# A change to a kernel

A Trainium2 kernel in raw Bass. Each change is traced through the code before it is run; then its result is given, and at the end why.

## The inputs

From the reference program:

~~~python
D_MODEL = 1024
BATCH = 1
SEQ = 512
DEPTH = 1
CTX_LEN = 256
GRID_W = 64
CHUNK = 64
EPS = 1e-6
GLA_HEADS = 4
GLA_DK = 64
GLA_DV = 128
GLA_INNER = GLA_HEADS * GLA_DV
GLA_RANK = 16
GLA_GATE_NORM = 16.0
SSD_HEADS = 8
SSD_P = 64
SSD_N = 64
SSD_GROUPS = 2
SSD_INNER = SSD_HEADS * SSD_P
SSD_CONV_DIM = SSD_INNER + 2 * SSD_GROUPS * SSD_N
CONV_K = 3
D_MIX = GLA_INNER + SSD_INNER
D_FF = -(-8 * D_MODEL // (3 * 256)) * 256
PROJ_SIZES = (GLA_HEADS * GLA_DK, GLA_HEADS * GLA_DK, GLA_INNER, GLA_INNER, 2 * GLA_RANK,
              SSD_INNER, SSD_CONV_DIM, 2 * SSD_HEADS)
D_IN_PROJ = sum(PROJ_SIZES)
PROJ_SPLITS = tuple(int(s) for s in np.cumsum(PROJ_SIZES)[:-1])
DEPTH_2 = 2
N_BRANCH = 4
BRANCH_WIDTH = 256
HEAD_DIM = 64
N_HEADS = BRANCH_WIDTH // HEAD_DIM
MLA_Q_RANK = 256
MLA_KV_RANK = 128
MLA_NOPE_DIM = 64
MLA_ROPE_DIM = 32
MLA_V_DIM = BRANCH_WIDTH // N_HEADS
ROPE_BASE = 10000.0
CONV_CH = BRANCH_WIDTH
CONV_WIDTH = 31
FORGET_BIAS_INIT = 3.0
TOP_K = 2
def setup_inputs(seed=0):
    out = dict(first_inputs(seed))
    for name, value in second_inputs(seed + 1).items():
        if name != "x":
            out[name + "_2"] = value
    return out
def setup_inputs(seed=0):
    import zlib
    import numpy as np
    out = dict(_drawn_inputs(seed))
    spreads = {}
    factors = {'conv_b': 4.02,
     'gla_bg_f': 2.769,
     'gla_bg_b': 2.969,
     'b_gate_2': 8.0,
     'b_forget_2': 56.232,
     'mla_q_norm_2': 8.0,
     'mla_kv_norm_2': 8.0,
     'conv_b_2': 6.546,
     'conv_ln_g_2': 7.291,
     'conv_ln_b_2': 8.0,
     'b_router_group_2': 4.623,
     'b_router_expert_2': 6.121}
    for name, (base, spread) in spreads.items():
        noise = np.random.default_rng([zlib.crc32(name.encode()), seed]).standard_normal(out[name].shape)
        drawn = base * np.exp(spread * noise) if base else spread * noise
        out[name] = jnp.asarray(drawn.astype(out[name].dtype))
    for name, factor in factors.items():
        out[name] = (out[name] * factor).astype(out[name].dtype)
    return out
~~~

## The kernel

This version passes the check below. Parts that the changes do not touch are left out, as marked.

~~~python
from contextlib import ExitStack, contextmanager
import numpy as np
import concourse.bass as bass
from concourse import mybir
F32 = mybir.dt.float32
F32R = mybir.dt.float32r
I32 = mybir.dt.int32
U32 = mybir.dt.uint32
ALU = mybir.AluOpType
ACT = mybir.ActivationFunctionType
AX = mybir.AxisListType
P = 128
D = 1024
KD = D // P
LAT, CTX = 512, 256
LT, CT = LAT // P, CTX // P
NT = LT + CT
HB = 512
EPS_A = 1e-6
GH, GK, GV = 4, 64, 128
GR = 16
GATE_NORM = 16.0
SH, SP_, SN = 8, 64, 64
# ... lines 24 to 26 left out
ROWS, GW = LAT // 64, 64
CONV_T = 6
C_Q, C_V, C_R, C_LR, C_Z, C_X, C_DT = 0, 512, 1024, 1536, 1568, 2080, 2848
# ... lines 30 to 47 left out
def build(nc, t):
    with ExitStack() as ctx:
# ... lines 50 to 53 left out
        RING = {"chunk_free", "all_done", "set_back", "clearing", "out_done",
                "tab_zero", "tab_put", "tab_in", "ov_in", "y_fill", "xg_in0", "xg_in1", "comb_in"} | {f"chunk_in{n}" for n in range(SLOTS)}
        def S(name):
            table = ring_sems if name in RING else layer_sems if inside["now"] else block_sems
            if name not in table:
                spare = [s for n, s in block_sems.items() if n not in taken] if table is layer_sems else []
                if spare:
                    n = next(n for n in block_sems if n not in taken)
                    taken.add(n)
                    table[name] = block_sems[n]
                else:
                    table[name] = ctx.enter_context(nc.semaphore(name if table is not layer_sems else "layer_" + name))
            return table[name]
# ... lines 67 to 73 left out
        ps = ctx.enter_context(nc.psum_tensor("banks", [P, 8, HB], F32))
        x_res = sb("x_res", [P, LT, D])
        def large(suffix, dt, held):
            return [held.enter_context(nc.sbuf_tensor(n + suffix, shape, dt)) for n, shape in (
                ("hT", [P, KD, LAT + CTX]),
                ("ring", [P, SLOTS, KD, HB]),
                ("arena", [P, ARENA]))]
        with ExitStack() as place:
            hT, ring, arena = large("", F32, place)
# ... lines 83 to 88 left out
        ones = sb("ones", [P, P])
# ... lines 90 to 93 left out
        one_c = sb("one_c", [P, 1])
# ... lines 95 to 97 left out
        def cut(at, *shape, of=None):
            of = arena if of is None else of
# ... lines 100 to 117 left out
        def mm(out, pairs):
            pairs = list(pairs)
            for i, (l, r) in enumerate(pairs):
                last = nc.tensor.matmul(out, l, r, start=(i == 0), stop=(i == len(pairs) - 1))
            return last
# ... lines 123 to 130 left out
        def slot(n):
            return ring[:, n % SLOTS, :, :]
        def mm3(out, terms, start, stop):
            terms = list(terms)
            for i, (lh, ll, rh, rl) in enumerate(terms):
# ... lines 136 to 139 left out
        def hi_unit(s):
            b = 4 * (s % 2)
            return hT_r[:, b:b + 4, LAT:LAT + CTX]
        def hi_cols(s, row, c0, w):
            r = 4 * (s % 2) + 2 * row + c0 // CTX
            return hT_r[:, r, LAT + c0 % CTX:LAT + c0 % CTX + w] if w <= CTX else hT_r[:, r:r + w // CTX, LAT:LAT + CTX]
        def unit_of(chunks, n, q):
            return chunks[:, n % SLOTS, 2 * q:2 * q + 2, :].rearrange("p k (c n) -> p (k c) n", n=CTX)
        def slot_lo(n):
            return ring_r[:, n % SLOTS, :, :]
        def split_hi(act, n, q, it, s):
            if q == 0:
                landed(act, n, it)
            act.wait_ge(S("unit_used"), s[0] + 1)
            nc.scalar.activation(hi_unit(s[1]), unit_of(ring, n, q), ACT.Copy).then_inc(S("unit_hi"), 1)
        def split_lo(dve, n, q, s):
            dve.wait_ge(S("unit_hi"), s[0] + 1)
            nc.vector.tensor_tensor(unit_of(ring_r, n, q), unit_of(ring, n, q), hi_unit(s[1]).bitcast(F32), ALU.subtract).then_inc(S("unit_lo"), 1)
        def parts_hi(act, name, hi, src):
            for h, x in zip(hi, src):
                nc.scalar.activation(h, x, ACT.Copy).then_inc(S(name + "_hi"), 1)
        def parts_lo(dve, name, hi, src, lo, at=0):
            for i, (h, x, l) in enumerate(zip(hi, src, lo)):
                dve.wait_ge(S(name + "_hi"), at + i + 1)
                nc.vector.tensor_tensor(l, x, h.bitcast(F32), ALU.subtract).then_inc(S(name + "_lo"), 1)
        def load(sp, n, it, halves):
            sp.wait_ge(S("chunk_free"), n + 1 + SLOTS * it)
            for dst, src in halves:
                sp.dma_start(dst, src).then_inc(S(f"chunk_in{n % SLOTS}"), 16)
        def landed(pe, n, it):
            pe.wait_ge(S(f"chunk_in{n % SLOTS}"), 32 * (n // SLOTS + 1) + 32 * it)
        def wsplit(n, src, width):
            v = src.rearrange("(k p) n -> p k n", p=P)
            s = slot(n)
            h = KD // 2
            return [(s[:, 0:h, 0:width], v[:, 0:h, :]), (s[:, h:KD, 0:width], v[:, h:KD, :])]
        def A(at, *shape):
            return cut(at, *shape)[0]
        def A_r(at, *shape):
            return cut(at, *shape, of=arena_r)[0]
        post_row = A(0, 2, D)
        mod_row = A(2048, 6 * D)
        mod_bias = A(8192, 6 * D)
        x_hat = A(14336, NT, D)
        x_ctx = A(20480, CT, D)
        mod_tmp = A(22528, P)
        gain_tmp = A(22656, P)
        convw_tmp = A(22784, P)
        c_silu = A(22928, KD, 2)
        post_gain = A(22944, 2, D)
        qk = A(2048, NT, 512)
        v_gla = A(5120, NT, 512)
        r_silu = A(8192, LT, 512)
        z_silu = A(10240, LT, 512)
        g_log = A(12288, NT, 512)
        dt_sp = A(15360, NT, 16)
        dt_a = A(15456, NT, 16)
        a_neg = A(15552, 16)
        d_skip = A(15568, SH)
        img = A(15616, CONV_T, ROWS + 2, GW + 2)
# ... lines 200 to 209 stand in the diff
        g_half = A(21504, 256)
        g_dist = A(21760, 256)
        g_eq = A(22016, 256)
        g_ek = A(22272, 256)
        g_q = A(22528, 256)
        g_k = A(22784, 256)
        g_kT = A(23040, 2, P)
        g_qz = A(23296, GH, P)
        g_att = A(23808, GH, P)
        g_s = A(24320, 2, P)
        g_sd = A(24576, 2, P)
        g_ecol = A(24832, 2)
        def flat(mem, at, *shape):
            v = mem[:, at:at + int(np.prod(shape))]
            return v if len(shape) == 1 else v.rearrange("p (a b) -> p a b", a=shape[0])
        hT_end = hT[:, CONV_T:KD, :].rearrange("p k n -> p (k n)")
        hT_front = hT[:, 0:CONV_T, :].rearrange("p k n -> p (k n)")
        lent = ring[:, LENT % SLOTS, :, :].rearrange("p k n -> p (k n)")
        s_cz = flat(hT_end, 0, SG, LAT)
        s_scm = flat(hT_end, 1024, SG, P)
        s_st = flat(hT_end, 1280, 256)
        y_ssd = flat(hT_front, 0, LT, 512)
        s_w = flat(hT_front, 2048, SH, P)
        s_au = flat(hT_front, 3072, SH, P)
        s_xdt = flat(hT_front, 4096, 512)
        s_sc = lent[:, 0:1024].rearrange("p (a b c) -> p a b c", a=LT, b=SG)
        s_l = flat(lent, 1024, SH, P)
        s_xw = flat(lent, 2048, 512)
        s_y = flat(lent, 2560, 512)
        s_sm = flat(lent, 3072, 64)
        o_mix = A(4096, LT, D)
        sq = A(21504, 2048)
        norm_rows = A(23552, 640)
        y_out = A(8192, LT, D)
        hid = A(2048, FT, LAT)
        ffn_sil = A(13312, 2, HB)
        f_out = A(18432, LT, D)
        xf_hat = A(14336, LT, D)
        up_x_hi = [A_r(18432 + LAT * k, LAT) for k in range(KD)]
        hT_lat = [hT[:, k, 0:LAT] for k in range(KD)]
        hT_lo = [hT_r[:, k, 0:LAT] for k in range(KD)]
# ... lines 251 to 253 left out
        gains_c = cols[:, 96:118]
        convw_c = cols[:, 118:172]
        def consts_pool(pool):
            g = nc.gpsimd
            for dst, v in ((ident, 0.0), (u_le, 1.0), (u_ge, 1.0), (u_lt, 1.0), (n_ge, -1.0), (ones, 1.0),
                           (nones, -1.0), (causal, 0.0), (eps_a, EPS_A), (eps_b, EPS_B), (one_c, 1.0),
                           (half_pi, 1.5707963267948966)):
                g.memset(dst[:, :], v)
# ... lines 262 to 271 left out
        def mod_sp(sp):
            w = t["w_mod"][0]
            for it, u in rounds(sp, 12, SLOTS):
                load(sp, N_MOD + u, it, wsplit(N_MOD + u, w[:, bass.ds(it * (SLOTS * HB) + u * HB, HB)], HB))
        def mod_act(act):
# ... lines 277 to 288 left out
            nc.scalar.activation(c_silu, ps[:, 5, 0:16].rearrange("p (r k) -> p k r", r=2), ACT.Silu).then_inc(S("cond_silu"), 1)
            act.wait_ge(S("mod_free"), SLOTS + 12)
            act.dma_start(mod_tmp[0:96, :], mod_row[0:2, :].rearrange("r (k p) -> r k p", p=P)).then_inc(S("mod_turned"), 16)
        def mod_pe(pe):
            pe.sem_inc(S("chunk_free"), SLOTS)
# ... lines 294 to 297 left out
            for it, u in rounds(pe, 12, SLOTS):
                landed(pe, N_MOD + u, it)
                pe.wait_ge(S("mod_free"), it * SLOTS + u + 1)
                mm(ps[0:2, u, :], [(c_silu[:, k, :], slot(N_MOD + u)[:, k, :]) for k in range(KD)]).then_inc(S("mod_acc"), 1)
                pe.drain().then_inc(S("chunk_free"), 1)
# ... lines 303 to 308 left out
            for i in range(4):
                last = nc.tensor.matmul(ps[:, i, :], ones[0:1, :], post_gain[0:1, i // 2, (i % 2) * HB:(i % 2 + 1) * HB],
                                        start=True, stop=True)
            last.then_inc(S("post_acc"), 1)
        def mod_dve(dve):
# ... lines 314 to 316 left out
            for it, u in rounds(dve, 12, SLOTS):
                dve.wait_ge(S("mod_acc"), it * SLOTS + u + 2)
                at = bass.ds(it * (SLOTS * HB) + u * HB, HB)
                V.tensor_tensor(mod_row[0:2, at], ps[0:2, u, :], mod_bias[0:2, at], ALU.add).then_inc(S("mod_free"), 1)
            dve.drain()
            for i, chunk in enumerate((2, 5)):
                V.tensor_tensor(post_gain[0:1, i, :], post_gain[0:1, i, :], mod_row[0:1, chunk * D:(chunk + 1) * D], ALU.mult)
# ... lines 324 to 329 left out
            for r, chunk, g in ((0, 1, 0), (1, 1, 0), (0, 4, 8)):
                at = 48 * r + 8 * chunk
                V.scalar_tensor_tensor(cols[:, at:at + 8], cols[:, at:at + 8], 1.0, gains_c[:, g:g + 8], ALU.add, ALU.mult)
            dve.wait_ge(S("post_acc"), 1)
            for i in range(4):
                V.tensor_copy(post_row[:, i // 2, (i % 2) * HB:(i % 2 + 1) * HB], ps[:, i, :])
        def rms_act(act, name, rows, junk):
            n = len(rows)
            for i, row in enumerate(rows):
                nc.scalar.activation(junk, row, ACT.Square, accum_out=stat[:, i:i + 1])
                act.drain()
            nc.scalar.activation(stat[:, 8:8 + n], stat[:, 0:n], ACT.Sqrt, bias=eps_a[:, :], scale=1.0 / D).then_inc(S(name + "_rms"), 1)
        def rms_dve(dve, name, rows, dst):
            n = len(rows)
            V = nc.vector
            dve.wait_ge(S(name + "_rms"), 1)
            V.reciprocal(stat[:, 16:16 + n], stat[:, 8:8 + n])
            dve.drain()
            for i, row in enumerate(rows):
                V.tensor_scalar(dst[:, i, :], row, stat[:, 16 + i:17 + i], None, ALU.mult).then_inc(S(name + "_hat"), 1)
        def turn_pe(pe, name, src, tiles, need, bank0=0, nk=KD):
            pe.wait_ge(S(need), tiles)
            g = 0
            for k in range(nk):
                for t0 in range(0, tiles, 4):
                    if g >= 2:
                        pe.wait_ge(S(name + "_free"), g - 1)
                    for i in range(t0, min(t0 + 4, tiles)):
                        last = nc.tensor.transpose(ps[:, bank0 + g % 2, (i - t0) * P:(i - t0 + 1) * P],
                                                   src[:, i, k * P:(k + 1) * P], ident[:, :])
                    last.then_inc(S(name + "_acc"), 1)
                    g += 1
        def turn_act(act, name, tiles, write, bank0=0, nk=KD):
            g = 0
            for k in range(nk):
                for t0 in range(0, tiles, 4):
                    w = (min(t0 + 4, tiles) - t0) * P
                    act.wait_ge(S(name + "_acc"), g + 1)
                    write(k, t0, w, ps[:, bank0 + g % 2, 0:w]).then_inc(S(name + "_free"), 1)
                    g += 1
        def modulated(chunk):
            def write(k, t0, w, src):
                r = 48 if t0 >= LT else 0
                return nc.scalar.activation(hT[:, k, t0 * P:t0 * P + w], src, ACT.Identity,
                                            scale=cols[:, r + 8 * (chunk + 1) + k:r + 8 * (chunk + 1) + k + 1],
                                            bias=cols[:, r + 8 * chunk + k:r + 8 * chunk + k + 1])
# ... lines 376 to 519 stand in the diff
                        V.tensor_scalar(lat, src, wcol, None, ALU.mult)
                    else:
                        V.scalar_tensor_tensor(lat, src, wcol, lat, ALU.mult, ALU.add)
                    dve.drain()
                for dx in range(3):
# ... lines 525 to 535 stand in the diff
            for i in range(NT):
                if i >= 2:
                    pe.wait_ge(S("xb_free"), i - 1)
                b = 2 * (i % 2)
                for k in range(4):
                    nc.tensor.transpose(ps[:, b, k * P:(k + 1) * P], xbc[:, k, tok_of(i)], ident[:, :])
                nc.tensor.transpose(ps[:, b + 1, 0:P], xbc[:, 4, tok_of(i)], ident[:, :]).then_inc(S("xb_acc"), 1)
            pe.wait_ge(S("cz_full"), 1)
            for i in range(LT):
                if i >= 2:
                    pe.wait_ge(S("sc_free"), i - 1)
                for g in range(SG):
                    last = mm(ps[:, 4 + i % 2, g * P:(g + 1) * P], [(xbc[:, 4, tok_of(i)], s_cz[:, g, tok_of(i)])])
                last.then_inc(S("sc_acc"), 1)
        def ssd_prep_act(act):
            A_ = nc.scalar.activation
            for i in range(NT):
                act.wait_ge(S("xb_acc"), i + 1)
                b = 2 * (i % 2)
                A_(xb_tok[:, i, 0:512], ps[:, b, :], ACT.Copy)
                A_(xb_tok[:, i, 512:640], ps[:, b + 1, 0:P], ACT.Copy).then_inc(S("xb_free"), 1)
            for i in range(LT):
                act.wait_ge(S("sc_acc"), i + 1)
                A_(s_sc[:, i, :, :], ps[:, 4 + i % 2, 0:256].rearrange("p (a b) -> p a b", a=SG), ACT.Copy).then_inc(S("sc_free"), 1)
        def ssd_prep_dve(dve):
            V = nc.vector
            V.memset(s_cz, 0.0)
            dve.drain()
            V.tensor_copy(s_cz[0:64, 0, :], xbc[0:64, 5, 0:LAT])
            V.tensor_copy(s_cz[64:128, 1, :], xbc[64:128, 5, 0:LAT])
            dve.drain().then_inc(S("cz_full"), 1)
        def heads(v, n, w):
            return v[:, :, None].to_broadcast([P, n, w])
        def scan_pe(pe):
            m = 0
            for n, (d, i) in enumerate(SCAN):
                lat = i < LT
                m += lat
                g = g_log[:, i, 256 * d:256 * (d + 1)]
                mm(ps[:, 0, 0:256], [(up_to[d][:, :], g)])
                mm(ps[:, 0, 256:512], [(ones[:, :], g)])
                for j in range(2):
                    last = mm(ps[:, 7, j:j + 1], [(g[:, j * P:(j + 1) * P], ones[:, 0:1])])
                last.then_inc(S("gla_cum"), 1)
                a = dt_a[:, i, SH * d:SH * (d + 1)]
                if lat:
                    pe.wait_ge(S("ssd_au"), m)
                    for b in range(2):
                        mm(ps[:, 4 + b, :], [(ones[:, :], s_au[:, 4 * b:4 * (b + 1), :].rearrange("p a b -> p (a b)"))])
                mm(ps[:, 3, 0:8], [(up_to[d][:, :], a)])
                mm(ps[:, 3, 8:16], [(ones[:, :], a)]).then_inc(S("ssd_cum"), 1)
                pe.wait_ge(S("gla_qk"), n + 1)
                if lat:
# ... lines 589 to 592 left out
                for j in range(2):
                    last = mm(ps[:, 2, 256 * j:256 * (j + 1)], [(g_k[:, j * P:(j + 1) * P], v_gla[:, i, 256 * j:256 * (j + 1)])])
                last.then_inc(S("gla_kv"), 1)
                pe.wait_ge(S("ssd_xw"), n + 1)
                mm(ps[:, 6, :], [(xb_tok[:, i, 512:640], s_xw)]).then_inc(S("ssd_bx"), 1)
                if not lat:
                    continue
                pe.wait_ge(S("gla_kq"), m)
                for h in range(GH):
                    last = mm(ps[:, 0, h * P:(h + 1) * P], [(g_kT[:, h // 2, :], g_qz[:, h, :])])
                last.then_inc(S("gla_att"), 1)
                pe.wait_ge(S("ssd_w"), m)
                for h in range(SH):
                    mm(ps[:, 4, 64 * h:64 * (h + 1)], [(s_w[:, h, :], s_xdt[:, 64 * h:64 * (h + 1)])])
                for g in range(SG):
                    last = mm(ps[:, 5, 256 * g:256 * (g + 1)], [(s_cz[:, g, tok_of(i)], s_st)])
                last.then_inc(S("ssd_y"), 1)
                pe.wait_ge(S("gla_attm"), m)
                for h in range(GH):
                    last = mm(ps[:, 1, h * P:(h + 1) * P], [(g_att[:, h, :], v_gla[:, i, h * GV:(h + 1) * GV]),
                                                           (g_qz[:, h, :], g_sd[:, h // 2, :])])
                last.then_inc(S("gla_out"), 1)
        def scan_act(act):
            A_ = nc.scalar.activation
            m = 0
            for n, (d, i) in enumerate(SCAN):
                lat = i < LT
                m += lat
# ... lines 621 to 623 left out
                A_(g_half, ps[:, 0, 256:512], ACT.Copy, scale=0.5)
                A_(g_ecol, ps[:, 7, 0:2], ACT.Exp, scale=0.5 / GATE_NORM).then_inc(S("gla_half"), 1)
# ... lines 626 to 628 left out
                A_(s_sm[:, 0:16], ps[:, 3, 0:16], ACT.Copy)
                act.drain()
                A_(s_sm[:, 16:24], s_sm[:, 0:8], ACT.Exp)
                A_(s_sm[:, 32:40], s_sm[:, 8:16], ACT.Exp).then_inc(S("ssd_small"), 1)
                act.wait_ge(S("gla_dist"), n + 1)
                A_(g_eq, g_dist, ACT.Exp, scale=1.0 / GATE_NORM)
                A_(g_ek, g_dist, ACT.Exp, scale=-1.0 / GATE_NORM).then_inc(S("gla_exp"), 1)
                act.wait_ge(S("ssd_wd"), n + 1)
                A_(s_sm[:, 24:32], s_sm[:, 24:32], ACT.Exp).then_inc(S("ssd_wexp"), 1)
                if not lat:
                    continue
                act.wait_ge(S("ssd_seg"), m)
                A_(s_l, s_l, ACT.Exp).then_inc(S("ssd_l"), 1)
                act.wait_ge(S("gla_turn"), m)
                A_(g_kT, ps[:, 7, 0:256].rearrange("p (a b) -> p a b", a=2), ACT.Copy)
                for e in range(2):
                    r = slice(64 * e, 64 * (e + 1))
                    last = A_(g_qz[r, e::2, :], ps[r, 7, 256:512].rearrange("p (a b) -> p a b", a=2), ACT.Copy)
                last.then_inc(S("gla_kq"), 1)
        def scan_dve(dve):
# ... lines 649 to 651 left out
            for n, (d, i) in enumerate(SCAN):
                lat = i < LT
                m += lat
# ... lines 655 to 658 left out
                dt = dt_sp[:, i, SH * d:SH * (d + 1)]
                xs = xb_tok[:, i, 0:512].rearrange("p (h k) -> p h k", h=SH)
                if lat:
                    V.tensor_tensor(s_au, up_to[d][:, None, :].to_broadcast([P, SH, P]),
                                    heads(dt_a[:, i, SH * d:SH * (d + 1)], SH, P), ALU.mult).then_inc(S("ssd_au"), 1)
                dve.wait_ge(S("gla_half"), n + 1)
                V.tensor_tensor(g_dist, ps[:, 0, 0:256], g_half, ALU.subtract).then_inc(S("gla_dist"), 1)
# ... lines 666 to 668 left out
                V.tensor_tensor(s_sm[:, 24:32], s_sm[:, 8:16], s_sm[:, 0:8], ALU.subtract).then_inc(S("ssd_wd"), 1)
                if lat:
                    V.tensor_tensor(s_l, ps[:, 4:6, :].rearrange("p a (h k) -> p (a h) k", k=P), heads(s_sm[:, 0:8], SH, P), ALU.subtract)
# ... lines 672 to 674 left out
                if lat:
                    V.scalar_tensor_tensor(g_q, qk[:, i, 0:256], GK ** -0.5, g_eq, ALU.mult, ALU.mult)
                V.tensor_tensor(g_k, qk[:, i, 256:512], g_ek, ALU.mult)
# ... lines 678 to 681 left out
                V.tensor_tensor(s_xw.rearrange("p (h k) -> p h k", h=SH), xs, heads(s_sm[:, 24:32], SH, 64), ALU.mult).then_inc(S("ssd_xw"), 1)
                if lat:
                    V.tensor_tensor(s_xdt.rearrange("p (h k) -> p h k", h=SH), xs, heads(dt, SH, 64), ALU.mult)
                    V.tensor_tensor(s_scm, s_sc[:, i, :, :], up_to[d][:, None, :].to_broadcast([P, SG, P]), ALU.mult)
                    dve.drain()
                    dve.wait_ge(S("ssd_l"), m)
                    for g in range(SG):
                        last = V.tensor_tensor(s_w[:, 4 * g:4 * (g + 1), :], s_l[:, 4 * g:4 * (g + 1), :],
                                               s_scm[:, g:g + 1, :].to_broadcast([P, 4, P]), ALU.mult)
                    last.then_inc(S("ssd_w"), 1)
                    dve.wait_ge(S("gla_att"), m)
                    V.tensor_tensor(g_att, ps[:, 0, :].rearrange("p (h k) -> p h k", h=GH),
                                    up_to[d][:, None, :].to_broadcast([P, GH, P]), ALU.mult).then_inc(S("gla_attm"), 1)
                    dve.wait_ge(S("ssd_y"), m)
                    V.tensor_tensor(s_y.rearrange("p (h k) -> p h k", h=SH), ps[:, 5, :].rearrange("p (h k) -> p h k", h=SH),
                                    heads(s_sm[:, 16:24], SH, 64), ALU.mult)
# ... lines 698 to 705 left out
                for g in range(SG):
                    r = slice(64 * g, 64 * (g + 1))
                    st = s_st[r, :].rearrange("p (h k) -> p h k", h=4)
                    V.tensor_tensor(st, st, s_sm[r, 32 + 4 * g:36 + 4 * g][:, :, None].to_broadcast([64, 4, 64]), ALU.mult)
# ... lines 710 to 764 left out
        def merge_act(act):
# ... lines 766 to 769 left out
            nc.scalar.activation(stat[:, 40:48], stat[:, 16:24], ACT.Sqrt, bias=eps_a[:, :], scale=1.0 / 256).then_inc(S("merge_rms"), 1)
# ... lines 771 to 776 left out
        def out_pe(pe):
            pe.drain().then_inc(S("chunk_free"), 1)
            turn_pe(pe, "o_turn", o_mix, LT, "merged")
            pe.wait_ge(S("o_turn_free"), KD)
            for j in range(2):
# ... lines 782 to 788 left out
                pe.drain().then_inc(S("chunk_free"), 1)
# ... lines 790 to 817 left out
        def up_pe(pe):
            pe.wait_ge(S("ffn_turn_free"), KD)
            pe.sem_inc(S("unit_used"), 2)
            pe.wait_ge(S("up_x_lo"), KD)
            for it, u in rounds(pe, UP, SLOTS):
                n, r = up_chunk(it, u)
                for q in range(4):
                    pe.wait_ge(S("unit_lo"), it * (4 * SLOTS) + 4 * u + q + 1)
                    for f in range(2):
# ... lines 827 to 829 left out
                        for m in range(2):
                            c0 = 256 * m + P * f
# ... lines 832 to 838 left out
                pe.drain().then_inc(S("chunk_free"), 1)
        def up_unit(it, u, q):
            return it * (4 * SLOTS) + 4 * u + q, q
        def up_act(act):
            parts_hi(act, "up_x", up_x_hi, hT_lat)
            split_hi(act, N_GU, 0, 0, (0, 0))
            for it, u in rounds(act, UP, SLOTS):
# ... lines 846 to 850 left out
                for f in range(2):
# ... lines 852 to 854 left out
                    nc.scalar.activation(ffn_sil[:, f, :], ps[:, 4 * (u % 2) + 2 * f, :], ACT.Silu).then_inc(S("ffn_silu"), 1)
        def up_dve(dve):
# ... lines 857 to 859 left out
            for it, u in rounds(dve, UP, SLOTS):
# ... lines 861 to 865 left out
                for f in range(2):
                    g = it * (2 * SLOTS) + 2 * u + f
                    dve.wait_ge(S("ffn_silu"), g + 1)
                    dst = hid[:, bass.ds(g, 1), :].rearrange("p a b -> p (a b)") if not isinstance(it, int) else hid[:, g, :]
                    nc.vector.tensor_tensor(dst, ffn_sil[:, f, :], ps[:, 4 * (u % 2) + 2 * f + 1, :], ALU.mult).then_inc(S("ffn_free"), 1)
# ... lines 871 to 879 left out
        def down_pe(pe):
            for k in range(FT):
# ... lines 882 to 888 left out
                if f == 1:
                    pe.drain().then_inc(S("chunk_free"), 1)
# ... lines 891 to 1080 left out
        def mla_pe(pe, R):
# ... lines 1082 to 1085 left out
            pe.wait_ge(S("x_turn_free"), KD)
            landed(pe, N_Z0, R)
            for i in range(LT):
                mm(ps[:, 2 + i, 0:420], [(hT[:, k, tok_of(i)], slot(N_Z0)[:, k, 0:420]) for k in range(KD)]).then_inc(S("z0_acc"), 1)
            pe.drain().then_inc(S("chunk_free"), 1)
# ... lines 1091 to 1093 left out
            for i in range(LT):
                mm(ps[:, 2 + i, 0:384], [(cq_t[:, k, tok_of(i)], slot(N_UQ)[:, k, 0:384]) for k in range(2)]).then_inc(S("uq_acc"), 1)
            for i in range(LT):
                pe.wait_ge(S("uq_free"), i + 1)
                mm(ps[:, 2 + i, :], [(ckv_t[:, tok_of(i)], slot(N_UQ)[:, 2, :])]).then_inc(S("uq_acc"), 1)
            pe.drain().then_inc(S("chunk_free"), 1)
            pe.wait_ge(S("roped"), 1)
            for g in range(2 * H2):
                src = (q_raw, k_raw)[g % 2]
# ... lines 1103 to 1108 left out
        def mla_act(act):
# ... lines 1110 to 1120 left out
            A_(stat[:, 12:16], stat[:, 4:8], ACT.Sqrt, bias=eps_b[:, :], scale=1.0 / 128).then_inc(S("z0_rms"), 1)
# ... lines 1122 to 1126 left out
            A_(stat[:, 32:48], f_tmp[:, :, :].rearrange("p a b -> p (a b)"), ACT.Ln, bias=one_c[:, :]).then_inc(S("f_ln"), 1)
            act.wait_ge(S("c2_full"), 1)
            def scaled(k, t0, w, src):
                dst = cq_t[:, k, :] if k < 2 else ckv_t
# ... lines 1131 to 1133 left out
            for i in range(LT):
                act.wait_ge(S("uq_acc"), i + 1)
                A_(q_raw[:, i, :, :], ps[:, 2 + i, 0:384].rearrange("p (h d) -> p h d", h=H2), ACT.Copy).then_inc(S("uq_free"), 1)
# ... lines 1137 to 1143 left out
            for g in range(2 * H2):
                act.wait_ge(S("mqk_acc"), g + 1)
                A_((mq_t, mk_t)[g % 2][0:MD, g // 2, :], ps[0:MD, 6 + g % 2, :], ACT.Copy).then_inc(S("mqk_free"), 1)
        def mla_dve(dve):
# ... lines 1148 to 1153 left out
            V.tensor_tensor(f_log[:, :, :], z0[:, :, 416:420], f_bias[:, None, :].to_broadcast([P, LT, H2]), ALU.add).then_inc(S("f_biased"), 1)
# ... lines 1155 to 1201 left out
        def soft_pe(pe, nm, q, k, v, p, pt, row=None):
# ... lines 1203 to 1232 left out
        def soft_act(act, nm, p, pt, scale, branch):
            def turned(u):
# ... lines 1235 to 1238 left out
                nc.scalar.activation(pt[h % 2][:, 0:i + 1, tok_of(i)], ps[:, 2 + u % 2, 0:(i + 1) * P].rearrange("p (a b) -> p a b", b=P),
                                     ACT.Copy).then_inc(S(nm + "_ptc"), 1)
# ... lines 1241 to 1254 left out
        def soft_dve(dve, nm, p, scale):
            V = nc.vector
            for u in range(UNITS):
# ... lines 1258 to 1262 left out
                V.tensor_scalar(stat[:, c:c + 1], stat[:, 4 + c:5 + c], -scale, None, ALU.mult).then_inc(S(nm + "_max"), 1)
# ... lines 1264 to 1268 left out
        def pj_pe(pe, R):
            pe.sem_inc(S("unit_used"), 2)
            for c, (n, tiles) in enumerate(pj_jobs):
# ... lines 1272 to 1289 left out
                pe.drain().then_inc(S("chunk_free"), 1)
# ... lines 1291 to 1376 left out
        def conv_dve(dve):
# ... lines 1378 to 1387 left out
            V.tensor_tensor(c_acc, c_acc, c_rs[:, None, :].to_broadcast([P, 2, LAT]), ALU.mult).then_inc(S("cv_hat"), 1)
        def conv_act(act):
            act.wait_ge(S("cv_var"), 1)
            nc.scalar.activation(c_rs, ps[:, 5, :], ACT.Sqrt, bias=eps_b[:, :], scale=1.0 / 256).then_inc(S("cv_std"), 1)
# ... lines 1392 to 1397 left out
        def sb_pe(pe):
            def logits(u):
# ... lines 1400 to 1402 left out
                nc.tensor.matmul(ps[:, u % 2, q0:LAT], s_k[:, h // 2, tok_of(k)], s_q[:, h, q0:LAT], start=True, stop=True).then_inc(S("sb_z"), 1)
# ... lines 1404 to 1428 left out
        def sb_act(act):
            A_ = nc.scalar.activation
            for u in range(UNITS + 1):
                if u < UNITS:
# ... lines 1433 to 1441 left out
                    A_(tt, tt, ACT.Ln, bias=one_c[:, :]).then_inc(S("sb_ln"), 1)
                if u:
                    h, k, q0 = sb_unit(u - 1)
                    act.wait_ge(S("sb_min"), u)
                    A_(sb_a[:, k, q0:LAT], sb_a[:, k, q0:LAT], ACT.Exp).then_inc(S("sb_exp"), 1)
# ... lines 1447 to 1476 left out
        def fsum_pe(pe):
            pe.wait_ge(S("ucum_full"), 1)
            pe.wait_ge(S("cv_full"), 1)
            mm(ps[:, 4, :], [(ones[:, :], c_acc[:, k, :]) for k in range(2)]).then_inc(S("cv_mean"), 1)
            for h in range(H2):
                if h == 2:
                    pe.wait_ge(S("cv_sq"), 1)
                    mm(ps[:, 5, :], [(ones[:, :], c_sq[:, k, :]) for k in range(2)]).then_inc(S("cv_var"), 1)
# ... lines 1485 to 1490 left out
        def gate_sp(sp, lay, R):
            w = at_layer("w_in_2", lay).rearrange("a (k p) n -> p (a k) n", p=P)
            for j in range(8):
                n, c0 = N_GT + j, 2468 + j * HB
                load(sp, n, R, [(slot(n)[:, 0:4, :], w[:, 0:4, c0:c0 + HB]), (slot(n)[:, 4:8, :], w[:, 4:8, c0:c0 + HB])])
            wo = at_layer("w_o_2", lay).rearrange("a (k p) n -> p (a k) n", p=P)
            for j in range(2):
                n, c0 = N_WO + j, j * HB
                load(sp, n, R, [(slot(n)[:, 0:4, :], wo[:, 0:4, c0:c0 + HB]), (slot(n)[:, 4:8, :], wo[:, 4:8, c0:c0 + HB])])
        def gate_pe(pe, R):
            pe.wait_ge(S("wbr_in"), 4 * 16)
            for j in range(8):
                br, half = divmod(j, 2)
                n = N_GT + j
                for q in range(4):
# ... lines 1506 to 1508 left out
                    for d in range(4):
# ... lines 1510 to 1514 left out
                        if q == 3:
                            c0 = half * HB + d * P
                            mm(ps[:, 4 + d, :], [(w_br[:, br, k, c0:c0 + P], yT[:, br, k, :]) for k in range(2)]).then_inc(S("gt_acc"), 1)
# ... lines 1518 to 1520 left out
                pe.drain().then_inc(S("chunk_free"), 1)
            pe.wait_ge(S("gt_free"), 32)
            for j in range(2):
# ... lines 1524 to 1536 left out
                pe.drain().then_inc(S("chunk_free"), 1)
# ... lines 1538 to 1548 left out
        def gate_act(act, lay, R):
# ... lines 1550 to 1559 left out
            for j in range(8):
                gate_run(j, split, merged_part)
                for d in range(4):
# ... lines 1563 to 1567 left out
                    nc.scalar.activation(gate_s[:, g % 2, :], ps[:, d, :], ACT.Sigmoid, bias=c2[:, col:col + 1]).then_inc(S("gt_sig"), 1)
# ... lines 1569 to 1571 left out
        def gate_dve(dve):
# ... lines 1573 to 1579 left out
            for j in range(8):
                gate_run(j, split, merged_part)
                for d in range(4):
                    g = 4 * j + d
                    dst = merged[:, 4 * (j % 2) + d, :]
# ... lines 1585 to 1604 left out
        def ln_act(act, which):
            act.wait_ge(S(which + "_var"), 1)
            nc.scalar.activation(stat[:, 0:LT], mv[:, :, 1], ACT.Sqrt, bias=eps_b[:, :]).then_inc(S(which + "_std"), 1)
# ... lines 1608 to 1626 left out
        def route_act(act, lay):
# ... lines 1628 to 1636 left out
            A_(gex, gex, ACT.Exp).then_inc(S("lg_exp"), 1)
            act.wait_ge(S("e_diff"), 1)
            A_(e_w[:, 1, :], e_w[:, 1, :], ACT.Exp).then_inc(S("e_exp"), 1)
        def route_pe(pe):
            pe.sem_inc(S("m_ready"), LT)
            turn_pe(pe, "m_turn", x_res, LT, "m_ready")
            pe.wait_ge(S("m_turn_free"), KD)
# ... lines 1644 to 1650 left out
            mm(ps[:, 3, 128:160], [(ones[:, :], ohs[:, j, :]) for j in range(LT)]).then_inc(S("rank_acc"), 1)
        def route_dve(dve):
# ... lines 1653 to 1666 left out
            V.tensor_tensor(gex, lg[:, :, 0:4], gmx[:, :, 0:1].to_broadcast([P, LT, 4]), ALU.subtract).then_inc(S("lg_shift"), 1)
# ... lines 1668 to 1685 left out
            V.tensor_tensor(e_w[:, 1, :], emx[:, :, 1], emx[:, :, 0], ALU.subtract).then_inc(S("e_diff"), 1)
# ... lines 1687 to 1790 left out
        def experts_sp(sp, lay, R):
# ... lines 1792 to 1805 left out
            with sp.If(n_over > 0):
                sp.wait_ge(S("chunk_free"), N_B + B_CHUNKS + SLOTS + SLOTS * R)
                sp.sem_inc(S("ov_dn"), 1)
                with sp.Fori(0, OVER, 1) as k:
                    e = lay * NE + sp.value_load(ove_i[0:1, bass.ds(k, 1)], min_val=0, max_val=NE - 1)
                    sp.wait_ge(S("ov_dn"), k + 1)
                    for dst, src in gu_halves(0, w[0][bass.ds(e, 1)], w[1][bass.ds(e, 1)]) + dn_halves(1, w[2][bass.ds(e, 1)]):
                        sp.dma_start(dst, src).then_inc(S("ov_w"), 16)
# ... lines 1814 to 1821 left out
        def experts_pe(pe, lay, R):
# ... lines 1823 to 1837 left out
            def up(b, c, n, it):
# ... lines 1839 to 1841 left out
                gate_up(c, slot(j)).then_inc(S("ex_gu"), 1)
                pe.drain().then_inc(S("chunk_free"), 1)
            def down(b, c, n, it):
# ... lines 1845 to 1850 left out
                pe.drain().then_inc(S("chunk_free"), 1)
# ... lines 1852 to 1865 left out
            with overflows(pe):
                pe.wait_ge(S("ex_yb"), NE + 2)
                with pe.Fori(0, OVER, 1) as k:
# ... lines 1869 to 1872 left out
                    gate_up(0, slot(0)).then_inc(S("ov_gu"), 1)
# ... lines 1874 to 2220 left out
~~~

## The check

Each version is built for the chip and then run in the instruction-level simulator with its race detector on. The run must end, and the outputs must be finite and agree with the reference within bounds. A version can fail by a data race, a semaphore race, a deadlock, NaN or inf, wrong values, a read of memory that it has not written, or a refusal by the build. The simulator fills memory that was never written with NaN and refuses most reads of bytes that still belong to an earlier tile.

## Change 1, to the kernel above

~~~diff
--- before.py
+++ after.py
@@ -200,10 +200,11 @@
         line = A(15616 + 3960, CONV_T, CTX + 2)
         lr_t = A(15616 + 3960 + 1548, 2, LAT + CTX)
         gate_w = A(22660, 2, 256)
-        gate_b = A(23172, 512)
-        dt_b = A(23684, 16)
+        dt_b = A(24980, 16)
         sp_t1 = A(23700, 512)
         sp_t2 = A(24212, 512)
+        conv_lat = [A(23172, LAT)] + [img[:, k, :, :].rearrange("p a b -> p (a b)")[:, 0:LAT] for k in range(CONV_T - 1)]
+        conv_ctx = [A(24724, CTX)] + [line[:, k, 0:CTX] for k in range(CONV_T - 1)]
         xbc = hT[:, 0:CONV_T, :]
         xb_tok = A(15616, NT, 640)
         y_gla = A(19456, LT, 512)
@@ -376,144 +377,127 @@
             return write
         pre_rows = [x_res[:, i, :] for i in range(LT)] + [x_ctx[:, i, :] for i in range(CT)]
         N_IN = 12
-        row_jobs = ([(0, i, 256 if i >= LT else 0, 256 if i >= LT else 512) for i in range(NT)]
-                    + [(1, i, 0, 512) for i in range(NT)] + [(2, i, 0, 512) for i in range(LT)]
-                    + [(3, i, 0, 512) for i in range(LT)])
-        col_jobs = [(4, k, 128) for k in range(4)] + [(5, k, 128) for k in range(2)]
+        row_jobs = ([(2, i, 256 if i >= LT else 0, 256 if i >= LT else 512) for i in range(NT)]
+                    + [(3, i, 0, 512) for i in range(NT)] + [(4, i, 0, 512) for i in range(LT)]
+                    + [(5, i, 0, 512) for i in range(LT)])
+        col_jobs = [(0, k) for k in range(4)] + [(1, k) for k in range(2)]
         tok_of = lambda i: slice(i * P, (i + 1) * P)
         strips = ((0, LAT), (LAT, CTX))
+        def logit_at(r):
+            return r // 2 if r % 2 and r // 2 < NT else None
         def proj_sp(sp):
             w = t["w_in"][0]
-            for j, c0 in enumerate((C_Q, C_V, C_R, C_Z, C_X)):
-                load(sp, N_IN + j, 0, wsplit(N_IN + j, w[:, c0:c0 + HB], HB))
-            n = N_IN + 5
+            load(sp, N_IN, 0, wsplit(N_IN, w[:, C_X:C_X + HB], HB))
+            n = N_IN + 1
             load(sp, n, 0, [
                 (slot(n)[:, :, 0:272], w[:, C_X + HB:C_DT + 16].rearrange("(k p) n -> p k n", p=P)),
                 (slot(n)[:, :, 272:304], w[:, C_LR:C_LR + 32].rearrange("(k p) n -> p k n", p=P))])
+            for j, c0 in enumerate((C_Q, C_V, C_R, C_Z)):
+                load(sp, n + 1 + j, 0, wsplit(n + 1 + j, w[:, c0:c0 + HB], HB))
         def proj_pe(pe):
-            g, chunk = 0, -1
+            g, chunk = 0, 0
             def bank():
                 if g >= 4:
                     pe.wait_ge(S("proj_free"), g - 3)
                 return g % 4
-            for c, i, c0, w in row_jobs:
-                if c != chunk:
-                    if chunk >= 0:
-                        pe.drain().then_inc(S("chunk_free"), 1)
-                    landed(pe, N_IN + c, 0)
-                    chunk = c
-                mm(ps[:, bank(), 0:w], [(hT[:, k, tok_of(i)], slot(N_IN + c)[:, k, c0:c0 + w]) for k in range(KD)]).then_inc(S("proj_acc"), 1)
-                g += 1
-            for c, k0, w in col_jobs:
+            def next_chunk(c):
+                nonlocal chunk
                 if c != chunk:
                     pe.drain().then_inc(S("chunk_free"), 1)
                     landed(pe, N_IN + c, 0)
                     chunk = c
+            landed(pe, N_IN, 0)
+            for c, k0 in col_jobs:
+                next_chunk(c)
                 for s0, sw in strips:
                     mm(ps[:, bank(), 0:sw], [(slot(N_IN + c)[:, k, k0 * P:(k0 + 1) * P], hT[:, k, s0:s0 + sw]) for k in range(KD)]).then_inc(S("proj_acc"), 1)
                     g += 1
+            w = slot(N_IN + 1)
             for d in range(2):
                 for s0, sw in strips:
-                    mm(ps[0:GR, bank(), 0:sw], [(slot(N_IN + 5)[:, k, 272 + GR * d:272 + GR * (d + 1)], hT[:, k, s0:s0 + sw]) for k in range(KD)]).then_inc(S("proj_acc"), 1)
+                    mm(ps[0:GR, bank(), 0:sw], [(w[:, k, 272 + GR * d:272 + GR * (d + 1)], hT[:, k, s0:s0 + sw]) for k in range(KD)]).then_inc(S("proj_acc"), 1)
                     g += 1
             pe.wait_ge(S("gate_in"), 8 * 16)
             for i in range(NT):
-                mm(ps[:, bank(), 0:16], [(hT[:, k, tok_of(i)], slot(N_IN + 5)[:, k, 256:272]) for k in range(KD)]
+                mm(ps[:, bank(), 0:16], [(hT[:, k, tok_of(i)], w[:, k, 256:272]) for k in range(KD)]
                    + [(ones[0:1, :], dt_b[0:1, :])]).then_inc(S("proj_acc"), 1)
                 g += 1
-            pe.wait_ge(S("proj_free"), g)
-            for i in range(NT):
-                if i >= 2:
-                    pe.wait_ge(S("logit_free"), i - 1)
+            gate_inputs = g
+            for r, (c, i, c0, wd) in enumerate(row_jobs):
+                next_chunk(c)
+                mm(ps[:, bank(), 0:wd], [(hT[:, k, tok_of(i)], slot(N_IN + c)[:, k, c0:c0 + wd]) for k in range(KD)]).then_inc(S("proj_acc"), 1)
+                g += 1
+                j = logit_at(r)
+                if j is None:
+                    continue
+                if j == 0:
+                    pe.wait_ge(S("proj_free"), gate_inputs)
+                if j >= 2:
+                    pe.wait_ge(S("logit_free"), j - 1)
                 for d in range(2):
-                    last = mm(ps[:, 4 + i % 2, 256 * d:256 * (d + 1)],
-                              [(lr_t[0:GR, d, tok_of(i)], gate_w[0:GR, d, :]), (ones[0:1, :], gate_b[0:1, 256 * d:256 * (d + 1)])])
+                    last = mm(ps[:, 4 + j % 2, 256 * d:256 * (d + 1)],
+                              [(lr_t[0:GR + 1, d, tok_of(j)], gate_w[0:GR + 1, d, :])])
                 last.then_inc(S("logit_acc"), 1)
         def proj_act(act):
+            A_ = nc.scalar.activation
             for d, n in enumerate(("f", "b")):
                 act.dma_start(gate_w[0:GR, d, :], t["gla_wg_" + n][0]).then_inc(S("gate_in"), 16)
-                act.dma_start(gate_b[0:1, 256 * d:256 * (d + 1)], t["gla_bg_" + n]).then_inc(S("gate_in"), 16)
+                act.dma_start(gate_w[GR:GR + 1, d, :], t["gla_bg_" + n]).then_inc(S("gate_in"), 16)
                 act.dma_start(dt_b[0:1, SH * d:SH * (d + 1)], t["dt_bias_" + n]).then_inc(S("gate_in"), 16)
                 act.dma_start(a_neg[:, SH * d:SH * (d + 1)], t["a_log_" + n].broadcast_to([P, SH])).then_inc(S("gate_in"), 16)
             act.dma_start(d_skip, t["d_skip"].broadcast_to([P, SH])).then_inc(S("skip_in"), 16)
             g = 0
             act.wait_ge(S("img_zero"), 1)
-            dsts = [qk, v_gla, r_silu, z_silu]
-            for c, i, c0, w in row_jobs:
+            def copy(dst, src, f=ACT.Copy):
+                nonlocal g
                 act.wait_ge(S("proj_acc"), g + 1)
-                nc.scalar.activation(dsts[c][:, i, c0:c0 + w], ps[:, g % 4, 0:w], ACT.Silu if c in (2, 3) else ACT.Copy).then_inc(S("proj_free"), 1)
+                A_(dst, src(ps[:, g % 4, :]), f).then_inc(S("proj_free"), 1)
                 g += 1
             for k in range(CONV_T):
-                act.wait_ge(S("proj_acc"), g + 1)
-                nc.scalar.activation(img[:, k, 1:ROWS + 1, 1:GW + 1], ps[:, g % 4, :].rearrange("p (a b) -> p a b", b=GW), ACT.Copy).then_inc(S("proj_free"), 1)
-                g += 1
-                act.wait_ge(S("proj_acc"), g + 1)
-                nc.scalar.activation(line[:, k, 1:CTX + 1], ps[:, g % 4, 0:CTX], ACT.Copy).then_inc(S("proj_free"), 1)
-                g += 1
+                copy(img[:, k, 1:ROWS + 1, 1:GW + 1], lambda b: b.rearrange("p (a b) -> p a b", b=GW))
+                copy(line[:, k, 1:CTX + 1], lambda b: b[:, 0:CTX])
             act.drain().then_inc(S("img_full"), 1)
             for d in range(2):
                 for s0, sw in strips:
-                    act.wait_ge(S("proj_acc"), g + 1)
-                    nc.scalar.activation(lr_t[0:GR, d, s0:s0 + sw], ps[0:GR, g % 4, 0:sw], ACT.Copy).then_inc(S("proj_free"), 1)
-                    g += 1
+                    copy(lr_t[0:GR, d, s0:s0 + sw], lambda b: b[0:GR, 0:sw])
             for i in range(NT):
-                act.wait_ge(S("proj_acc"), g + 1)
-                nc.scalar.activation(dt_sp[:, i, :], ps[:, g % 4, 0:16], ACT.Copy).then_inc(S("proj_free"), 1)
-                g += 1
-            for i in range(NT):
-                act.wait_ge(S("logit_acc"), i + 1)
-                if i:
-                    act.wait_ge(S("logit_free"), i)
-                nc.scalar.activation(sp_t1, ps[:, 4 + i % 2, :], ACT.Abs)
-                act.drain()
-                nc.scalar.activation(sp_t1, sp_t1, ACT.Exp, scale=-1.0)
-                act.drain()
-                nc.scalar.activation(sp_t2, sp_t1, ACT.Ln, bias=one_c[:, :]).then_inc(S("logit_log"), 1)
-            act.wait_ge(S("gate_in"), 8 * 16)
-            act.drain()
-            nc.scalar.activation(sp_t1[:, 0:96], dt_sp.rearrange("p a b -> p (a b)"), ACT.Abs)
-            act.drain()
-            nc.scalar.activation(sp_t1[:, 0:96], sp_t1[:, 0:96], ACT.Exp, scale=-1.0)
-            nc.scalar.activation(a_neg, a_neg, ACT.Exp)
-            act.drain()
-            nc.scalar.activation(sp_t1[:, 96:192], sp_t1[:, 0:96], ACT.Ln, bias=one_c[:, :]).then_inc(S("dt_log"), 1)
+                copy(dt_sp[:, i, :], lambda b: b[:, 0:16])
+            dsts = {2: qk, 3: v_gla, 4: r_silu, 5: z_silu}
+            for r, (c, i, c0, w) in enumerate(row_jobs):
+                copy(dsts[c][:, i, c0:c0 + w], lambda b: b[:, 0:w], ACT.Silu if c in (4, 5) else ACT.Copy)
+                j = logit_at(r)
+                if j is not None:
+                    act.wait_ge(S("logit_acc"), j + 1)
+                    if j:
+                        act.wait_ge(S("logit_free"), j)
+                    A_(sp_t1, ps[:, 4 + j % 2, :], ACT.Abs)
+                    act.drain()
+                    A_(sp_t1, sp_t1, ACT.Exp, scale=-1.0)
+                    act.drain()
+                    A_(sp_t2, sp_t1, ACT.Ln, bias=one_c[:, :]).then_inc(S("logit_log"), 1)
+                if r == 2 * NT:
+                    act.wait_ge(S("gate_in"), 8 * 16)
+                    act.drain()
+                    A_(sp_t1[:, 0:96], dt_sp.rearrange("p a b -> p (a b)"), ACT.Abs)
+                    act.drain()
+                    A_(sp_t1[:, 0:96], sp_t1[:, 0:96], ACT.Exp, scale=-1.0)
+                    A_(a_neg, a_neg, ACT.Exp)
+                    act.drain()
+                    A_(sp_t1[:, 96:192], sp_t1[:, 0:96], ACT.Ln, bias=one_c[:, :]).then_inc(S("dt_log"), 1)
             for k in range(CONV_T):
                 act.wait_ge(S("conv_acc"), k + 1)
-                nc.scalar.activation(xbc[:, k, :], xbc[:, k, :], ACT.Silu, bias=gains_c[:, 16 + k:17 + k])
+                A_(xbc[:, k, 0:LAT], conv_lat[k], ACT.Silu, bias=gains_c[:, 16 + k:17 + k])
+                A_(xbc[:, k, LAT:LAT + CTX], conv_ctx[k], ACT.Silu, bias=gains_c[:, 16 + k:17 + k])
         def proj_pool(pool):
             nc.gpsimd.memset(img, 0.0)
+            nc.gpsimd.memset(lr_t[0:GR + 1, :, :], 1.0)
             nc.gpsimd.memset(line, 0.0).then_inc(S("img_zero"), 1)
         def proj_dve(dve):
             V = nc.vector
-            for i in range(NT):
-                dve.wait_ge(S("logit_log"), i + 1)
-                V.scalar_tensor_tensor(g_log[:, i, :], ps[:, 4 + i % 2, :], 0.0, sp_t2, ALU.min, ALU.subtract).then_inc(S("logit_free"), 1)
-            dve.drain()
-            flat = dt_sp.rearrange("p a b -> p (a b)")
-            dve.wait_ge(S("dt_log"), 1)
-            V.tensor_scalar(sp_t2[:, 0:96], sp_t1[:, 0:96], 1.0, None, ALU.add)
-            dve.drain()
-            V.tensor_scalar(sp_t2[:, 0:96], sp_t2[:, 0:96], -1.0, 1e-30, ALU.add, ALU.max)
-            dve.drain()
-            V.reciprocal(sp_t2[:, 0:96], sp_t2[:, 0:96])
-            dve.drain()
-            V.tensor_tensor(sp_t2[:, 0:96], sp_t2[:, 0:96], sp_t1[:, 0:96], ALU.mult)
-            V.tensor_tensor(sp_t2[:, 96:192], sp_t1[:, 0:96], sp_t1[:, 0:96], ALU.mult)
-            dve.drain()
-            V.tensor_tensor(sp_t2[:, 0:96], sp_t2[:, 0:96], sp_t1[:, 96:192], ALU.mult)
-            V.tensor_tensor(sp_t2[:, 96:192], sp_t1[:, 0:96], sp_t2[:, 96:192], ALU.subtract)
-            dve.drain()
-            V.tensor_tensor(sp_t2[:, 0:96], sp_t2[:, 0:96], sp_t2[:, 96:192], ALU.max)
-            dve.drain()
-            V.scalar_tensor_tensor(flat, flat, 0.0, sp_t2[:, 0:96], ALU.max, ALU.add)
-            dve.drain()
-            V.scalar_tensor_tensor(dt_a, dt_sp, -1.0, a_neg[:, None, :].to_broadcast([P, NT, 16]), ALU.mult, ALU.mult)
             dve.wait_ge(S("img_full"), 1)
-            pairs = [(dy, dx) for dy in range(3) for dx in range(3)]
             for k in range(CONV_T):
-                lat = xbc[:, k, 0:LAT].rearrange("p (a b) -> p a b", b=GW)
-                ctxl = xbc[:, k, LAT:LAT + CTX]
-                for n, (dy, dx) in enumerate(pairs):
+                lat = conv_lat[k].rearrange("p (a b) -> p a b", b=GW)
+                for n, (dy, dx) in enumerate((dy, dx) for dy in range(3) for dx in range(3)):
                     wcol = convw_c[:, 6 * (3 * dy + dx) + k:6 * (3 * dy + dx) + k + 1]
                     src = img[:, k, dy:dy + ROWS, dx:dx + GW]
                     if n == 0:
@@ -525,11 +509,33 @@
                     wcol = convw_c[:, 6 * (3 + dx) + k:6 * (3 + dx) + k + 1]
                     src = line[:, k, dx:dx + CTX]
                     if dx == 0:
-                        V.tensor_scalar(ctxl, src, wcol, None, ALU.mult)
+                        V.tensor_scalar(conv_ctx[k], src, wcol, None, ALU.mult)
                     else:
-                        V.scalar_tensor_tensor(ctxl, src, wcol, ctxl, ALU.mult, ALU.add)
+                        V.scalar_tensor_tensor(conv_ctx[k], src, wcol, conv_ctx[k], ALU.mult, ALU.add)
                     done = dve.drain()
                 done.then_inc(S("conv_acc"), 1)
+                dve.wait_ge(S("logit_log"), k + 1)
+                V.scalar_tensor_tensor(g_log[:, k, :], ps[:, 4 + k % 2, :], 0.0, sp_t2, ALU.min, ALU.subtract).then_inc(S("logit_free"), 1)
+            dve.drain()
+            flat = dt_sp.rearrange("p a b -> p (a b)")
+            dve.wait_ge(S("dt_log"), 1)
+            V.tensor_scalar(sp_t2[:, 0:96], sp_t1[:, 0:96], 1.0, None, ALU.add)
+            dve.drain()
+            V.tensor_scalar(sp_t2[:, 0:96], sp_t2[:, 0:96], -1.0, 1e-30, ALU.add, ALU.max)
+            dve.drain()
+            V.reciprocal(sp_t2[:, 0:96], sp_t2[:, 0:96])
+            dve.drain()
+            V.tensor_tensor(sp_t2[:, 0:96], sp_t2[:, 0:96], sp_t1[:, 0:96], ALU.mult)
+            V.tensor_tensor(sp_t2[:, 96:192], sp_t1[:, 0:96], sp_t1[:, 0:96], ALU.mult)
+            dve.drain()
+            V.tensor_tensor(sp_t2[:, 0:96], sp_t2[:, 0:96], sp_t1[:, 96:192], ALU.mult)
+            V.tensor_tensor(sp_t2[:, 96:192], sp_t1[:, 0:96], sp_t2[:, 96:192], ALU.subtract)
+            dve.drain()
+            V.tensor_tensor(sp_t2[:, 0:96], sp_t2[:, 0:96], sp_t2[:, 96:192], ALU.max)
+            dve.drain()
+            V.scalar_tensor_tensor(flat, flat, 0.0, sp_t2[:, 0:96], ALU.max, ALU.add)
+            dve.drain()
+            V.scalar_tensor_tensor(dt_a, dt_sp, -1.0, a_neg[:, None, :].to_broadcast([P, NT, 16]), ALU.mult, ALU.mult)
         SCAN = [(0, 4), (0, 5), (0, 0), (0, 1), (0, 2), (0, 3), (1, 5), (1, 4), (1, 3), (1, 2), (1, 1), (1, 0)]
         up_to = (u_le, u_ge)
         def ssd_prep_pe(pe):
~~~

### Trace

**Step 1. Hunks in order.**
- Layout: `gate_b` goes. `dt_b` moves from 23684 to 24980. New `conv_lat` and `conv_ctx` cover 23172, 24724 and the planes of `img` and `line`.
- Jobs: conv columns become chunks 0 and 1; q, v, r, z become 2 to 5. `logit_at` is new.
- `proj_sp`: load order changes to match.
- `proj_pe`: columns, low rank and dt come first, then rows with logits interleaved (banks 0-3, and 4/5). The bias is folded into a 17-row contraction.
- `proj_act`: same order through `copy`; the bias DMA goes to `gate_w[GR:GR+1]`; Silu now reads the conv buffers.
- `proj_pool`: a memset of `lr_t` rows 0-16 to 1.0.
- `proj_dve`: convolution first, with one logit per `k`, then the dt arithmetic.

**Step 2. Arena addresses.** `img` is 6·10·66 = 3960, so 15616 to 19576. `line` is 1548, to 21124. `lr_t` is 1536, to 22660. `gate_w` is 512, to 23172. `conv_lat[0]` runs 23172 to 23684, `sp_t1` 23700 to 24212, `sp_t2` to 24724, `conv_ctx[0]` to 24980, `dt_b` to 24996. These are disjoint. Does 24996 fit in `ARENA`? The furthest printed view is `post_gain`, 22944 + 2048 = 24992, four words short of 24996. The value of `ARENA` is in a left-out line, so the printed code neither proves nor refutes the last four words. This stays a residual risk.

**Step 3. Chunks.** `proj_sp` loads `N_IN` (C_X), `N_IN + 1` (two DMAs: 272 columns, then 32 at 272:304), then four more. Each load has two DMAs, so `landed`'s 32 per use holds. In `proj_pe`, `chunk` starts at 0 with `landed(pe, N_IN, 0)`; `next_chunk` releases at 0→1, 1→2, 2→3, 3→4 and 4→5, five increments. The old code also gave five. The sixth release stays with `out_pe`'s opening drain, so slots and counts agree. Columns 256:272 are dt and 272:304 low rank, read before the move to chunk 2.

**Step 4. `proj_acc` and `proj_free`.** PE: 6·2 = 12 column groups, 4 low rank, 6 dt, so `gate_inputs` = 22; then 6+6+4+4 = 20 rows, 42 in all. ACT copies image then line for each of six, then four, six and twenty, in the same order. At g = 4, bank 0 waits for `proj_free` ≥ 1; at g = 24, bank 0 waits for 21, which is copy 20's release; at g = 41, bank 1 waits for 38. `copy` takes `ps[:, g % 4, :]` before incrementing `g`, and each lambda runs at once, so late binding of `w` or `sw` does no harm.

**Step 5. Logit handshake.** `logit_at` gives r = 1, 3, 5, 7, 9, 11 for j = 0 to 5; r = 13 gives 6, which is rejected.
- j = 0: PE waits for `proj_free` 22, reachable since ACT's first 22 copies need only PE work already issued. Bank 4 is written and `logit_acc` becomes 1. ACT computes `sp_t2`, and `logit_log` becomes 1. DVE finishes conv 0 and reads bank 4; `logit_free` becomes 1.
- j = 1: ACT waits for `logit_free` 1 before rewriting `sp_t1` and `sp_t2`.
- j = 2: PE waits for `logit_free` 1 before reusing bank 4, whose last reader was DVE at k = 0.
- j = 5: PE waits for 4, ACT for 5, DVE for `logit_log` 6.

Could it deadlock? DVE's first convolution (k = 0) needs only `img_full`, given after the first 12 copies. Each later `logit_free` wait names an earlier j, so no cycle forms. PE running on into later rows stops on `proj_free`, which ACT supplies after its current logit.

**Step 6. PSUM collisions.** ACT reads bank 4 + j%2 only after `logit_free` j, when DVE has finished j−1; DVE reads j after `logit_log`, which follows ACT's Abs. PE may write j+1 meanwhile, in the other bank. Nothing shares a bank at once.

**Step 7. The ones row.** Pool writes `lr_t[0:17]` before the `line` memset that signals `img_zero`. Each Q7 core takes its share in instruction order, and completion of `line` gathers all eight, so the signal covers both. ACT waits for `img_zero`, then overwrites rows 0-15 over 0:512 and 512:768 for both d; row 16 stays 1.0. PE's read follows `proj_free` 22, hence the memset. The bias rows are DMAs counted in `gate_in`: 2·4 = 8, and PE waits for the full 128. The 17-row operands both start at partition 0, legal for PE, and the sum is the old product plus bias.

Does the earlier memset hit a live `x_ctx` (20480 to 22528)? The standing `line` memset already covers 20480 to 21124 at the same point, and `img` covers part of `x_hat`. The block boundary itself is left out, so its ordering is inferred.

**Step 8. Convolution in place of dead planes.** k = 0 reads `img` plane 0 and writes 23172. k = 1 reads plane 1 and writes plane 0's first 512 words, after k = 0's last tap and drain. k = 5 reads plane 5 and writes plane 4. No later trip touches plane k−1, so ACT's late Silu finds it intact. `line` follows the same shift: 256 words of a 258-word plane. Each accumulating tap has a drain behind it. The borders DVE reads were zeroed before `img_zero`, then ACT, then `img_full`.

**Step 9. Writes to `xbc`.** `xbc` is `hT` tiles 0-5, PE's moving and stationary data. ACT writes it only after all 42 `proj_acc` waits, so the z rows have finished with it. The halves 0:512 and 512:768 are both written, each after `conv_acc` k+1. DVE no longer writes there.

**Step 10. dt section.** At r = 12 all six logits are issued and `act.drain()` precedes reuse of `sp_t1`. DVE never reads `sp_t1` for logits. `dt_sp` is complete and `gate_in` covers `a_neg`. DVE waits for `dt_log` after its last `g_log` and a drain before rewriting `sp_t2`; ACT no longer touches either. Table interleaving costs time only.

**Step 11. Weighing.** No race, cycle, unwritten read or changed value came out of the traced lines. The riskiest new access is the convolution writing `img` plane k−1, closed by the drain behind each tap and `conv_acc`. The remaining doubt is `dt_b` ending at 24996 against an unseen `ARENA`; if that were too small, the build would be met first. The forecast is a pass.

Verdict before the run: it passes the check (chance of passing: 84 in 100).

### Result

The version passed the check.

## Why change 1 passed

A near version failed with a data race:

~~~text
PsumBankConflict: PSUM bank conflict (core 0): PE WRITE(banks) and the earlier PE WRITE(banks) both use PSUM bank 4, partitions 0-31, and nothing orders them: the earlier instruction is PE instruction #351 and engine PE is only synchronized with PE instructions through #334. PSUM collision: two Tensor Engine matmuls from different row tiles (stationary operands at SBUF partitions 0 and 32, tiling mode 32x128) write the same PSUM bank quadrant (partitions 0-127 and 0-127) without ordering. The PE array runs different row tiles of one tiling mode concurrently; on trn2 this is NRT error 1004 (PSUM_COLLISION) at 4 or more fp32 columns per matmul and silently wrong sums at 1-2 columns.
[cut]
~~~

From that version to this one:

~~~diff
--- before.py
+++ after.py
@@ -201,7 +201,5 @@
         lr_t = A(15616 + 3960 + 1548, 2, LAT + CTX)
         gate_w = A(22660, 2, 256)
-        gate_b = A(21124, 512)[32:33, :]
-        dt_b = A(21636, 16)[32:33, :]
-        one_row = ones[32:33, :]
+        dt_b = A(24980, 16)
         sp_t1 = A(23700, 512)
         sp_t2 = A(24212, 512)
@@ -423,5 +421,5 @@
             for i in range(NT):
                 mm(ps[:, bank(), 0:16], [(hT[:, k, tok_of(i)], w[:, k, 256:272]) for k in range(KD)]
-                   + [(one_row, dt_b)]).then_inc(S("proj_acc"), 1)
+                   + [(ones[0:1, :], dt_b[0:1, :])]).then_inc(S("proj_acc"), 1)
                 g += 1
             gate_inputs = g
@@ -439,5 +437,5 @@
                 for d in range(2):
                     last = mm(ps[:, 4 + j % 2, 256 * d:256 * (d + 1)],
-                              [(lr_t[0:GR, d, tok_of(j)], gate_w[0:GR, d, :]), (one_row, gate_b[:, 256 * d:256 * (d + 1)])])
+                              [(lr_t[0:GR + 1, d, tok_of(j)], gate_w[0:GR + 1, d, :])])
                 last.then_inc(S("logit_acc"), 1)
         def proj_act(act):
@@ -445,6 +443,6 @@
             for d, n in enumerate(("f", "b")):
                 act.dma_start(gate_w[0:GR, d, :], t["gla_wg_" + n][0]).then_inc(S("gate_in"), 16)
-                act.dma_start(gate_b[:, 256 * d:256 * (d + 1)], t["gla_bg_" + n]).then_inc(S("gate_in"), 16)
-                act.dma_start(dt_b[:, SH * d:SH * (d + 1)], t["dt_bias_" + n]).then_inc(S("gate_in"), 16)
+                act.dma_start(gate_w[GR:GR + 1, d, :], t["gla_bg_" + n]).then_inc(S("gate_in"), 16)
+                act.dma_start(dt_b[0:1, SH * d:SH * (d + 1)], t["dt_bias_" + n]).then_inc(S("gate_in"), 16)
                 act.dma_start(a_neg[:, SH * d:SH * (d + 1)], t["a_log_" + n].broadcast_to([P, SH])).then_inc(S("gate_in"), 16)
             act.dma_start(d_skip, t["d_skip"].broadcast_to([P, SH])).then_inc(S("skip_in"), 16)
@@ -493,4 +491,5 @@
         def proj_pool(pool):
             nc.gpsimd.memset(img, 0.0)
+            nc.gpsimd.memset(lr_t[0:GR + 1, :, :], 1.0)
             nc.gpsimd.memset(line, 0.0).then_inc(S("img_zero"), 1)
         def proj_dve(dve):
~~~

The bias add in the logit product is the weak place. `proj_pe` now issues one matmul per direction into bank `4 + j % 2`: `(lr_t[0:GR + 1, d, tok_of(j)], gate_w[0:GR + 1, d, :])`. Its stationary operand starts at partition 0 and contracts 17 rows, so every logit write comes from one row tile. Row 16 of `lr_t` stays 1.0 from the Pool memset, ACT overwrites only `lr_t[0:GR, ...]`, and the bias lands in `gate_w[GR:GR + 1, d, :]` under `gate_in`.

The near version issued two matmuls per direction: one from `lr_t[0:GR, ...]` at partition 0, one from `one_row = ones[32:33, :]`. The message gives bank 4, stationary partitions 0 and 32, mode 32x128. In this loop only the logit matmuls use bank 4, so the pair is likely the low-rank product and a bias product, though the two instructions are not named as lines. The deciding rule is in the message and in the Trainium skill's PSUM page: TensorE writes from different row tiles of one tiling mode may not share a bank and quadrant unordered. Queue order on PE does not supply that order.

The kernel before the change also used two matmuls, but `ones[0:1, :]` and `gate_b[0:1, ...]` start at partition 0, the same row tile as `lr_t[0:GR, ...]`.

On a chip. No chip run of this version is shown, and a pass in the simulator leaves that open.

The trace in hindsight. The forecast was right. Step 7 decided the point that matters, with "17-row operands both start at partition 0"; it gave this as operand legality and did not connect it to row tiles. Step 6 weighed PE against ACT and DVE in banks 4 and 5, not PE against PE. Step 11 named the convolution planes as the riskiest access, a sound closure but not the near version's fault. Recounted: 42 groups, `gate_inputs` 22, five in-block chunk releases, `dt_b` ending at 24996 against `post_gain` at 24992. Step 2's doubt about `ARENA` and Step 7's inferred block boundary rested on left-out lines; the pass settles both for the checker only.

To carry over. When a bias or other small term joins an accumulation as its own matmul, compare the start partitions of all stationary operands that write the same bank and quadrant: short contractions of one tiling mode starting at 0 and at 32 are different row tiles and need ordering, whereas an extra row in one operand adds no second tile.
